# A change to a kernel

A Trainium2 kernel in Tile for eight cores. Each change is traced through the code before it is run; then its result is given, and at the end why.

## The inputs

From the reference program:

~~~python
D_MODEL = 1024
BATCH = 1
SEQ = 1024
DEPTH = 1
GRID_W = 64
HEAD_DIM_A = 128
N_Q_HEADS_A = 8
N_KV_HEADS_A = 2
ROPE_THETA = 10000.0
Q_BLOCK = 128
HEAD_DIM_B = 64
N_HEADS_PER_DIL = 4
DIL_PAIRS = ((128, 1), (512, 4), (2048, 16))
N_HEADS_B = N_HEADS_PER_DIL * len(DIL_PAIRS)
BAND_BLOCK = 64
N_REL_BUCKETS = 32
REL_MAX_DIST = 1024
D_FF = 4 * D_MODEL
D_PLE = 256
NORM_EPS = 1e-6
NEG_INF = -1e30
SPLIT_SIZES = (
    N_Q_HEADS_A * HEAD_DIM_A,
    N_KV_HEADS_A * HEAD_DIM_A,
    N_KV_HEADS_A * HEAD_DIM_A,
    N_HEADS_B * HEAD_DIM_B,
    N_HEADS_B * HEAD_DIM_B,
    N_HEADS_B * HEAD_DIM_B,
    D_MODEL,
    D_MODEL,
)
D_IN_PROJ = sum(SPLIT_SIZES)
kernel_name = "hybrid_gqa_axialrope_dilated_swa_sqrelu_ple"
_drawn_inputs = setup_float32
def setup_float32(seed: int = 0) -> dict:
    key = jax.random.key(0)
    ks = jax.random.split(key, 20)
    f32 = jnp.float32
    def w(k, shape, fan_in):
        return jax.random.normal(k, shape, f32) * (fan_in ** -0.5)
    def gain(k, shape):
        return 1.0 + 0.05 * jax.random.normal(k, shape, f32)
    return {
        "x": jax.random.normal(ks[0], (BATCH, SEQ, D_MODEL), f32),
        "p": jax.random.normal(ks[1], (DEPTH, BATCH, SEQ, D_PLE), f32),
        "norm_mix_g": gain(ks[2], (DEPTH, D_MODEL)),
        "w_in": w(ks[3], (DEPTH, D_MODEL, D_IN_PROJ), D_MODEL),
        "b_gate": 0.02 * jax.random.normal(ks[4], (DEPTH, 2 * D_MODEL), f32),
        "q_norm_g": gain(ks[5], (DEPTH, HEAD_DIM_A)),
        "k_norm_g": gain(ks[6], (DEPTH, HEAD_DIM_A)),
        "rel_bias": 0.5 * jax.random.normal(ks[7], (N_REL_BUCKETS, N_HEADS_B), f32),
        "w_out_a": w(ks[8], (DEPTH, N_Q_HEADS_A * HEAD_DIM_A, D_MODEL), N_Q_HEADS_A * HEAD_DIM_A),
        "w_out_b": w(ks[9], (DEPTH, N_HEADS_PER_DIL * HEAD_DIM_B, D_MODEL), N_HEADS_PER_DIL * HEAD_DIM_B),
        "w_out": w(ks[10], (DEPTH, D_MODEL, D_MODEL), D_MODEL),
        "norm_mlp_g": gain(ks[11], (DEPTH, D_MODEL)),
        "w_ff1": w(ks[12], (DEPTH, D_MODEL, D_FF), D_MODEL),
        "w_ff2": w(ks[13], (DEPTH, D_FF, D_MODEL), D_FF),
        "norm_ple_g": gain(ks[14], (DEPTH, D_MODEL)),
        "w_ple_gate": w(ks[15], (DEPTH, D_MODEL, D_MODEL), D_MODEL),
        "w_ple": w(ks[16], (DEPTH, D_PLE, D_MODEL), D_PLE),
        "final_norm_g": gain(ks[17], (D_MODEL,)),
    }
def setup_float32(seed=0):
    import zlib
    import numpy as np
    out = dict(_drawn_inputs(seed))
    spreads = {}
    factors = {'norm_mix_g': 8.0,
     'b_gate': 8.0,
     'q_norm_g': 8.0,
     'k_norm_g': 8.0,
     'norm_ple_g': 200.0,
     'norm_mlp_g': 6.028,
     'p': 3.615,
     'w_ple_gate': 5.135,
     'w_ple': 3.623}
    for name, (base, spread) in spreads.items():
        noise = np.random.default_rng([zlib.crc32(name.encode()), seed]).standard_normal(out[name].shape)
        drawn = base * np.exp(spread * noise) if base else spread * noise
        out[name] = __import__('jax').numpy.asarray(drawn.astype(out[name].dtype))
    for name, factor in factors.items():
        out[name] = (out[name] * factor).astype(out[name].dtype)
    return out
def setup_inputs():
    return {k: jnp.asarray(v).astype(jnp.bfloat16) for k, v in setup_float32(0).items()}
~~~

## The kernel

This version passes the check below. Lines that stand in the diff are not repeated here, as marked.

~~~python
import math
# ... lines 2 to 7 stand in the diff
ACT = mybir.ActivationFunctionType
ALU = mybir.AluOpType
AX = mybir.AxisListType
EPS = 1e-6
NEG = -1e30
# ... lines 13 to 19 stand in the diff
    n = np.abs(rel)
    large = me + (np.log(np.maximum(n, 1) / me) / math.log(1024 / me) * (nb - me)).astype(np.int32)
    return ret + np.where(n < me, n, np.minimum(large, nb - 1)).astype(np.int32)
def _consts():
    inv = np.power(np.float32(10000.0), -np.arange(0, 64, 2, dtype=np.float32) / np.float32(64))
    rope = np.zeros((8, 128, 2, 128), np.float32)
    for c in range(8):
        r = 8 * np.arange(128) + RHO[c]
        for half, pos in ((0, r // 64), (1, r % 64)):
            ang = pos.astype(np.float32)[:, None] * inv[None, :]
            co, si = np.cos(ang), np.sin(ang)
            b = 64 * half
            rope[c, :, 0, b:b + 32] = co
            rope[c, :, 0, b + 32:b + 64] = co
            rope[c, :, 1, b:b + 32] = -si
            rope[c, :, 1, b + 32:b + 64] = si
    oh = np.zeros((33, 1408), np.float32)
    for v in range(640):
        o = v - 320
        oh[_bucket(np.array(o)) if abs(o) <= 64 else 32, v] = 1
    for v in range(512):
        o = v - 256
        oh[_bucket(np.array(o * 4)) if abs(o) <= 64 else 32, 640 + v] = 1
    for v in range(256):
        d = v - 128
        ok = d % 2 == 0 and abs(d // 2) <= 64
        oh[_bucket(np.array(d // 2 * 16)) if ok else 32, 1152 + v] = 1
    ident = np.concatenate([np.eye(128), np.eye(128)[::-1]], 1).astype(np.float32)
    b16 = ml_dtypes.bfloat16
    return rope.reshape(8, 128, 256), oh.astype(b16), np.ascontiguousarray(ident).astype(b16)
def kernel(tc, ins, outs):
    nc = tc.nc
    pe, dve, act, pool, sp = nc.tensor, nc.vector, nc.scalar, nc.gpsimd, nc.sync
    out = outs[0]
    rope_np, oh_np, id_np = _consts()
    rope_d = nc.inline_tensor(rope_np, name="rope_tab")
    oh_d = nc.inline_tensor(oh_np, name="onehot_tab")
    id_d = nc.inline_tensor(id_np, name="ident_tab")
    def sync_dep(frm, to):
# ... lines 59 to 68 stand in the diff
        cp = es.enter_context(tc.sbuf_pool(name="cst", bufs=1))
        wp = es.enter_context(tc.sbuf_pool(name="wts", bufs=10))
        tp2 = es.enter_context(tc.sbuf_pool(name="tmp2", bufs=2))
        dp = es.enter_context(tc.tile_pool(name="drm", bufs=1, space=bass.MemoryType.DRAM))
        pmm = es.enter_context(tc.psum_pool(name="pmm", bufs=2))
        pS = es.enter_context(tc.psum_pool(name="pS", bufs=2))
        ptp = es.enter_context(tc.psum_pool(name="ptp", bufs=2))
        def mmt(nm="mm"):
            return pmm.tile([128, 512], F32, name=nm, tag="mm")
        def St(nm="S"):
# ... lines 79 to 96 stand in the diff
        dve.tensor_copy(IH[:], ident[:, 0:128])
# ... lines 98 to 124 stand in the diff
            ms = cp.tile([128, w], F32, name=nm + "_ms")
            dve.tensor_scalar(ms[:], ss, 1.0 / n, EPS, ALU.mult, ALU.add)
# ... lines 127 to 147 stand in the diff
            pool.tensor_tensor(tabs[:, n, 0, :], rope[:, 0:128], qkg[:, n, :], ALU.mult)
            gv = qkg[:, n, :].rearrange("p (a b f) -> p a b f", a=2, b=2)
            tv = tabs[:, n, 1, :].rearrange("p (a b f) -> p a b f", a=2, b=2)
            rv = rope[:, 128:256].rearrange("p (a b f) -> p a b f", a=2, b=2)
            for b in range(2):
                pool.tensor_tensor(tv[:, :, b, :], rv[:, :, b, :], gv[:, :, 1 - b, :], ALU.mult)
            if sc != 1.0:
                pool.tensor_scalar(tabs[:, n], tabs[:, n], sc, None, ALU.mult)
        def rope_apply(ps, n, nh, dst, nm):
            a = tp2.tile([128, nh, 128], F32, name=nm + "_a", tag="ropea")
            b = tp2.tile([128, nh, 128], F32, name=nm + "_b", tag="ropeb")
            dve.tensor_tensor(a[:], ps, tabs[:, n, 0, :].unsqueeze(1).to_broadcast([128, nh, 128]), ALU.mult)
            pv = ps.rearrange("p h (a b f) -> p h a b f", a=2, b=2)
            bv = b[:].rearrange("p h (a b f) -> p h a b f", a=2, b=2)
            tv = tabs[:, n, 1, :].rearrange("p (a b f) -> p a b f", a=2, b=2)
            for s in range(2):
                dve.tensor_tensor(bv[:, :, :, s, :], pv[:, :, :, 1 - s, :], tv[:, :, s, :].unsqueeze(1).to_broadcast([128, nh, 2, 32]), ALU.mult)
            return a, b
        kv = mmt("kv")
        for k in range(8):
            pe.matmul(kv[:], lhsT=hT[:, k, :], rhs=w_kv[:, k, :], start=k == 0, stop=k == 7)
        mineA = cp.tile([128, 512], FH, name="mineA")
        ssk = cp.tile([128, 2], F32, name="ssk")
        for g in range(2):
            act.activation(junk[:, 0:128], kv[:, 128 * g:128 * g + 128], ACT.Square, accum_out=ssk[:, g:g + 1])
        act.activation(mineA[:, 256:512], kv[:, 256:512], ACT.Copy)
        rsk = rstd_of(ssk[:], 128, 2, "nk")
        ka, kb_ = rope_apply(kv[:, 0:256].rearrange("p (h d) -> p h d", h=2), 1, 2, None, "kr")
        dve.tensor_tensor(ka[:], ka[:], kb_[:], ALU.add)
        krot = cp.tile([128, 2, 128], FH, name="krot")
        dve.tensor_tensor(krot[:], ka[:], rsk[:].unsqueeze(2).to_broadcast([128, 2, 128]), ALU.mult)
        tk = tpt("tk")
# ... lines 180 to 190 stand in the diff
            for k in range(8):
                pe.matmul(q[:], lhsT=hT[:, k, :], rhs=wq[:, k, :], start=k == 0, stop=k == 7)
            for g in range(4):
                act.activation(junk[:, 0:128], q[:, 128 * g:128 * g + 128], ACT.Square, accum_out=ssq[:, 4 * half + g:4 * half + g + 1])
            qa, qb_ = rope_apply(q[:].rearrange("p (h d) -> p h d", h=4), 0, 4, None, "qr")
            qrot = tp2.tile([128, 4, 128], FH, name="qrot", tag="qrot")
            dve.tensor_tensor(qrot[:], qa[:], qb_[:], ALU.add)
            tq = tpt("tq")
            for g in range(4):
# ... lines 200 to 213 stand in the diff
        def projT(w, ncol, nm):
            ps = mmt(nm)
            for j in range(ncol // 128):
                for k in range(8):
# ... lines 218 to 242 stand in the diff
                m = min(512, n - s)
                bp = mmt("bp")
# ... lines 245 to 275 stand in the diff
            if scale is not None:
                nb = tp2.tile([128, 1], F32, name="negb", tag="negb")
                dve.tensor_tensor(nb[:], nm_[:], scale, ALU.mult)
            else:
                nb = nm_
            P = tp2.tile([128, 1024], FH, name="P", tag="P")
            l = tp2.tile([128, 1], F32, name="l", tag="l")
            act.activation(P[:, 0:w], S[:, 0:w], ACT.Exp, bias=nb[:], scale=scale if scale is not None else 1.0, accum_out=l[:])
            rl = tp2.tile([128, 1], F32, name="rl", tag="rl")
            dve.reciprocal(rl[:], l[:])
            Pn = tp2.tile([128, 1024], FH, name="Pn", tag="Pn")
            dve.tensor_scalar(Pn[:, 0:w], P[:, 0:w], rl[:, 0:1], None, ALU.mult)
            t = tpt("tP")
            for c in range(w // 128):
                pe.transpose(t[:, 128 * c:128 * c + 128], Pn[:, 128 * c:128 * c + 128], IH)
            PT = tp2.tile([128, 1024], FH, name="PT", tag="PT")
            hw = (w // 256) * 128
            dve.tensor_copy(PT[:, 0:hw], t[:, 0:hw])
            act.activation(PT[:, hw:w], t[:, hw:w], ACT.Copy)
            return PT
        oT = cp.tile([128, 8, 128], FH, name="oT")
        for hd in range(8):
            g = hd // 4
            S = St()
            for c in range(2):
                pe.matmul(S[:, 512 * c:512 * c + 512], lhsT=QT[:, hd, :], rhs=gA[:, 4 * c:4 * c + 4, 128 * g:128 * g + 128], start=True, stop=True)
            PT = softmax(S, 1024, rsq[:, hd:hd + 1], "A")
            o = mmt("o")
# ... lines 304 to 311 stand in the diff
                j, po = 2 * jj + hf, 64 * hf
# ... lines 313 to 348 stand in the diff
            for j in range(4):
                for k in range(8):
                    pe.matmul(ya[:, 128 * j:128 * j + 128], lhsT=woa[c][:, k, 128 * j:128 * j + 128], rhs=oT[:, k, :], start=k == 0, stop=k == 7)
            m1 = tp2.tile([128, 512], F32, name="m1", tag="ropea")
            dve.scalar_tensor_tensor(m1[:], tg[:, 4 * c:4 * c + 4, :].rearrange("p a r -> p (a r)"), 1.0, ya[:], ALU.add, ALU.mult)
            yb = mmt("yb")
            for j in range(4):
                for k in range(2):
                    n0 = 512 * c + 128 * j
                    pe.matmul(yb[:, 128 * j:128 * j + 128], lhsT=wob[:, k, n0:n0 + 128], rhs=oTB[:, k, :], start=k == 0, stop=k == 1)
# ... lines 359 to 448 stand in the diff
            sp.dma_start(out=ov[:, b], in_=al[:, :, b, :])
~~~

## The check

Each version is built for the chip and then run in the instruction-level simulator with its race detector on. The run must end, and the outputs must be finite and agree with the reference within bounds. A version can fail by a data race, a semaphore race, a deadlock, NaN or inf, wrong values, a read of memory that it has not written, or a refusal by the build. The simulator fills memory that was never written with NaN and refuses most reads of bytes that still belong to an earlier tile. Tile gives a tile its slot at its first write; tiles of one tag take their slots in the order in which the code first writes them, while other ready work may be reordered; a deadlock over slots is found when the kernel is built. The race detector takes semaphore waits and drains, with what follows from them, as order. Queue order serves between TensorE's matmuls and transposes, except in the row-tile case below; on another engine it does not order a compute instruction's write after an earlier compute instruction's read, whatever the distance. It also counts as data races, when nothing orders them, two engines on one PSUM bank and 32-partition quadrant, reads included; two matmuls from different row tiles of one tiling mode into one bank and quadrant; and two Pool instructions in which different Q7 cores both read or both write the same 16 partitions, the cores being counted from each operand's start partition. A wait on an engine's compute instruction covers its earlier compute instructions. Most reads of SBUF or PSUM bytes last written under another tensor's name are refused, padding included.

## Change 1, to the kernel above

~~~diff
--- before.py
+++ after.py
@@ -2,6 +2,8 @@
 import numpy as np
 import ml_dtypes
 from concourse import mybir, bass
+from concourse.libnrt import TRN2_NUM_CORES_PER_NODE as NODE, PhysicalAddress, get_dma_mask_from_physical, logical_to_physical_core_id
+from concourse.kernels.custom_comms.operand import DstId, remote_transfer
 F32 = mybir.dt.float32
 BF = mybir.dt.bfloat16
 FH = mybir.dt.float16
@@ -13,7 +15,17 @@
 RHO = [4 * (c & 1) + (c >> 1) for c in range(8)]
 CORES = [list(range(8))]
 def input_shard_spec():
-    return {}
+    return {"w_ff1": (None, None, "hbm"), "w_ff2": (None, "hbm", None)}
+def _p2p(tc, cc, slot, dst, src, peer):
+    for arm in tc.SwitchCoreId([mybir.EngineType.Pool], n=2 * NODE):
+        lg = arm.logical % NODE
+        q = lg - lg % 8 + peer(lg % 8)
+        to = logical_to_physical_core_id(q, arm.node_id_4 & 1, trn_type="TRN2")
+        pa = PhysicalAddress.from_phys(to)
+        mask = get_dma_mask_from_physical(arm.pa.phys, to)
+        assert mask == 0xFFFF
+        cc.remote_dma_fused([remote_transfer(dst_ids=[DstId(rid=pa.rid, pnc=pa.pnc)], dma_engine_mask=mask, remote_sem=cc.sems[slot].sem, src=src, dst=dst)])
+    cc.wait_inc(cc.sems[slot], 16, acquire=[dst])
 def _bucket(rel):
     nb, me = 16, 8
     ret = (rel > 0).astype(np.int32) * nb
@@ -59,10 +71,7 @@
         tc.add_manual_dep(frm.ins, to.ins.name, mybir.DependencyInfo(mybir.DependencyClass.Sync, mybir.DependencyReason.DATA), reason="pace")
     spid = sp.partition_id()
     srho = sp.snap((spid % 2) * 4 + spid // 2, min_val=0, max_val=7)
-    apid = act.partition_id()
-    arho = act.snap((apid % 2) * 4 + apid // 2, min_val=0, max_val=7)
-    ar4 = act.snap(apid // 2, min_val=0, max_val=3)
-    ae = act.snap(apid % 2, min_val=0, max_val=1)
+    se = sp.snap(spid % 2, min_val=0, max_val=1)
     import contextlib
     es = contextlib.ExitStack()
     with es:
@@ -79,18 +88,47 @@
             return pS.tile([128, 1024], F32, name=nm, tag="S")
         def tpt(nm="tp", dt=FH):
             return ptp.tile([128, 1024], dt, name=nm, tag="tp")
-        def wload(src, a, b, nm):
+        hist = []
+        def wload(src, a, b, nm, after=None):
             t = wp.tile([128, 4096], BF, name=nm, tag="w")
             v = t[:, 0:a * b].rearrange("p (a b) -> p a b", a=a)
             d = sp.dma_start(out=v, in_=src)
+            if len(hist) >= 3:
+                sync_dep(d, hist[-3])
+            if after is not None:
+                sync_dep(d, after)
+            hist.append(d)
             return v, d
+        gA = cp.tile([128, 8, 512], FH, name="gA", tag="gAh")
+        gB_ = cp.tile([128, 4112], FH, name="gB", tag="gBx")
+        gB = gB_[:, 0:4096].rearrange("p (r f) -> p r f", r=8)
+        pool.memset(gB_[:, 4096:4112], 0.0)
+        rB1 = cp.tile([128, 512], FH, name="rB1")
+        rh2 = cp.tile([128, 8, 128], BF, name="rh2")
+        ry = cp.tile([128, 1024], F32, name="ry")
+        allo = cp.tile([128, 8, 1024], BF, name="allo")
+        cc = es.enter_context(tc.collective(replica_groups=CORES, shared_outs=[gA[:], gB, rB1[:], rh2[:], ry[:], allo[:]], sems=6))
         x_t = cp.tile([128, 1024], BF, name="x_t")
         xr = ins["x"][0].rearrange("(i r) d -> i r d", r=8)
         sp.dma_start(out=x_t[:].unsqueeze(1), in_=xr[:, bass.ds(srho, 1), :])
         w_in = ins["w_in"][0].rearrange("(p k) n -> p k n", k=8)
         w_kv, _ = wload(w_in[:, :, 1024:1536], 8, 512, "w_kv")
+        relb = cp.tile([33, 12], BF, name="relb")
+        pool.memset(relb[32:33, :], NEG)
+        sp.dma_start(out=relb[0:32, :], in_=ins["rel_bias"][:, :])
+        oh = cp.tile([33, 1408], BF, name="oh")
+        sp.dma_start(out=oh[:], in_=oh_d[:, :])
         w_q0, _ = wload(w_in[:, :, 0:512], 8, 512, "w_q0")
         w_q1, _ = wload(w_in[:, :, 512:1024], 8, 512, "w_q1")
+        w_kb0, _ = wload(w_in[:, :, 2304:2816], 8, 512, "w_kb0")
+        vrows = cp.tile([32, 128], BF, name="vrows")
+        sp.dma_start(out=vrows[0:16, :], in_=ins["b_gate"][0].rearrange("(j p) -> j p", p=128))
+        sp.dma_start(out=vrows[16:24, :], in_=ins["norm_mlp_g"][0].rearrange("(j p) -> j p", p=128))
+        sp.dma_start(out=vrows[24:32, :], in_=ins["norm_ple_g"][0].rearrange("(j p) -> j p", p=128))
+        p_t = cp.tile([128, 256], BF, name="p_t")
+        sp.dma_start(out=p_t[:].unsqueeze(1), in_=ins["p"][0, 0].rearrange("(i r) d -> i r d", r=8)[:, bass.ds(srho, 1), :])
+        fgb = cp.tile([128, 1024], BF, name="fgb")
+        sp.dma_start(out=fgb[:], in_=ins["final_norm_g"][:].unsqueeze(0).to_broadcast([128, 1024]))
         ident = cp.tile([128, 256], BF, name="ident")
         act.dma_start(out=ident[:], in_=id_d[:, :])
         IH = cp.tile([128, 128], FH, name="IH")
@@ -98,27 +136,12 @@
         IH = IH[:]
         I, J = ident[:, 0:128], ident[:, 128:256]
         rope = cp.tile([128, 256], F32, name="rope")
-        act.dma_start(out=rope[:].unsqueeze(1), in_=rope_d[:, :, :].rearrange("c i k -> i c k")[:, bass.ds(apid, 1), :])
+        sp.dma_start(out=rope[:].unsqueeze(1), in_=rope_d[:, :, :].rearrange("c i k -> i c k")[:, bass.ds(spid, 1), :])
         gmix = cp.tile([128, 8], BF, name="gmix")
         act.dma_start(out=gmix[:], in_=ins["norm_mix_g"][0].rearrange("(p k) -> p k", k=8))
         qkg = cp.tile([128, 2, 128], BF, name="qkg")
         act.dma_start(out=qkg[:, 0, :], in_=ins["q_norm_g"][0:1, :].partition_broadcast(128) if False else ins["q_norm_g"][0:1, :].to_broadcast([128, 128]))
         act.dma_start(out=qkg[:, 1, :], in_=ins["k_norm_g"][0:1, :].to_broadcast([128, 128]))
-        relb = cp.tile([33, 12], BF, name="relb")
-        pool.memset(relb[32:33, :], NEG)
-        act.dma_start(out=relb[0:32, :], in_=ins["rel_bias"][:, :])
-        oh = cp.tile([33, 1408], BF, name="oh")
-        act.dma_start(out=oh[:], in_=oh_d[:, :])
-        gmlp = cp.tile([128, 8], BF, name="gmlp")
-        act.dma_start(out=gmlp[:], in_=ins["norm_mlp_g"][0].rearrange("(p k) -> p k", k=8))
-        gple = cp.tile([128, 8], BF, name="gple")
-        act.dma_start(out=gple[:], in_=ins["norm_ple_g"][0].rearrange("(p k) -> p k", k=8))
-        bgr = cp.tile([16, 128], BF, name="bgr")
-        act.dma_start(out=bgr[:], in_=ins["b_gate"][0].rearrange("(j p) -> j p", p=128))
-        p_t = cp.tile([128, 256], BF, name="p_t")
-        act.dma_start(out=p_t[:].unsqueeze(1), in_=ins["p"][0, 0].rearrange("(i r) d -> i r d", r=8)[:, bass.ds(arho, 1), :])
-        fgb = cp.tile([128, 1024], BF, name="fgb")
-        act.dma_start(out=fgb[:], in_=ins["final_norm_g"][:].unsqueeze(0).to_broadcast([128, 1024]))
         mhalf = cp.tile([128, 8], F32, name="mhalf")
         pool.memset(mhalf[:], -0.5)
         def rstd_of(ss, n, w, nm):
@@ -127,21 +150,28 @@
             r = cp.tile([128, w], F32, name=nm + "_rs")
             pool.tensor_tensor(r[:], ms[:], mhalf[:, 0:w], ALU.pow)
             return r
-        def transpose_cols(src, g, nm, dt=BF):
-            t = tpt(nm + "_tp", dt)
-            sv = src.rearrange("r (p k) -> r p k", k=8)
-            for k in range(8):
-                pe.transpose(t[:, 128 * k:128 * k + 128], sv[:, :, k], I if dt is BF else IH)
-            o = cp.tile([128, 8, 128], dt, name=nm, tag="hTx")
-            dve.tensor_tensor(o[:], t[:].rearrange("p (k r) -> p k r", k=8), g.unsqueeze(2).to_broadcast([128, 8, 128]), ALU.mult)
-            return o
-        junk = cp.tile([128, 1024], F32, name="junk")
+        def rstd_parts(parts, nm):
+            ms = cp.tile([128, 1], F32, name=nm + "_ms")
+            dve.scalar_tensor_tensor(ms[:], parts[:, 0:1], EPS, parts[:, 1:2], ALU.add, ALU.add)
+            r = cp.tile([128, 1], F32, name=nm + "_rs")
+            pool.tensor_tensor(r[:], ms[:], mhalf[:, 0:1], ALU.pow)
+            return r
+        def transpose_half(o, src, g, half, nm, dt, perm):
+            t = ptp.tile([128, 512], dt, name=nm + "_tp", tag="tp")
+            for k in range(4):
+                kk = 4 * half + k
+                col = src.rearrange("r (p k) -> r p k", k=8)[:, :, kk] if perm else src[:, 128 * kk:128 * kk + 128]
+                pe.transpose(t[:, 128 * k:128 * k + 128], col, I if dt is BF else IH)
+            dve.tensor_tensor(o[:, 4 * half:4 * half + 4, :], t[:].rearrange("p (k r) -> p k r", k=4), g[:, 4 * half:4 * half + 4].unsqueeze(2).to_broadcast([128, 4, 128]), ALU.mult)
+        junk = cp.tile([128, 1024], BF, name="junk")
         ss0 = cp.tile([128, 1], F32, name="ss0")
         act.activation(junk[:], x_t[:], ACT.Square, accum_out=ss0[:])
         rs0 = rstd_of(ss0[:], 1024, 1, "n0")
         h = cp.tile([128, 1024], FH, name="h", tag="hb")
         dve.tensor_scalar(h[:], x_t[:], rs0[:, 0:1], None, ALU.mult)
-        hT = transpose_cols(h[:], gmix[:], "hT", FH)
+        hT = cp.tile([128, 8, 128], FH, name="hT")
+        for half in range(2):
+            transpose_half(hT, h[:], gmix[:], half, "hT", FH, True)
         tabs = cp.tile([128, 2, 2, 128], F32, name="tabs")
         qs = 128.0 ** -0.5
         for n, sc in ((1, 1.0), (0, qs)):
@@ -180,11 +210,9 @@
         for g in range(2):
             pe.transpose(tk[:, 128 * g:128 * g + 128], krot[:, g, :], IH)
         evk = dve.tensor_copy(mineA[:, 0:256], tk[:, 0:256])
-        gA = cp.tile([128, 8, 512], FH, name="gA", tag="gAh")
-        with tc.collective(replica_groups=CORES, shared_outs=[gA[:]], sems=1) as cc:
-            inc = cc.remote_dma_broadcast_einops(gA[:], mineA[:], remote_sem=cc.sems[0], repeat="R p f -> S p R f")
-            cc.wait_inc(cc.sems[0], inc, acquire=[gA[:]])
-        QT = cp.tile([128, 8, 128], FH, name="QT")
+        inc = cc.remote_dma_broadcast_einops(gA[:], mineA[:], remote_sem=cc.sems[0], repeat="R p f -> S p R f")
+        cc.wait_inc(cc.sems[0], inc, acquire=[gA[:]])
+        QT = cp.tile([128, 8, 128], FH, name="QT", tag="QTx")
         ssq = cp.tile([128, 8], F32, name="ssq")
         for half, wq in enumerate((w_q0, w_q1)):
             q = mmt("q")
@@ -200,14 +228,13 @@
                 pe.transpose(tq[:, 128 * g:128 * g + 128], qrot[:, g, :], IH)
             act.activation(QT[:, 4 * half:4 * half + 4, :], tq[:, 0:512].rearrange("p (h r) -> p h r", h=4), ACT.Copy)
         rsq = rstd_of(ssq[:], 128, 8, "nq")
-        w_kb0, d0 = wload(w_in[:, :, 2304:2816], 8, 512, "w_kb0")
-        sync_dep(d0, evk)
+        w_vb0, _ = wload(w_in[:, :, 3072:3584], 8, 512, "w_vb0", after=evk)
         w_kb1, _ = wload(w_in[:, :, 2816:3072], 8, 256, "w_kb1")
-        w_vb0, _ = wload(w_in[:, :, 3072:3584], 8, 512, "w_vb0")
         w_vb1, _ = wload(w_in[:, :, 3584:3840], 8, 256, "w_vb1")
         w_qb0, _ = wload(w_in[:, :, 1536:2048], 8, 512, "w_qb0")
         w_qb1, _ = wload(w_in[:, :, 2048:2304], 8, 256, "w_qb1")
-        mineB = cp.tile([128, 1024], FH, name="mineB")
+        mineB = cp.tile([128, 512], FH, name="mineB")
+        mineB1 = cp.tile([128, 512], FH, name="mineB1")
         kT2 = cp.tile([128, 2, 128], FH, name="kT2")
         v2 = cp.tile([128, 256], FH, name="v2")
         QTB = cp.tile([128, 6, 128], FH, name="QTB")
@@ -218,25 +245,15 @@
                     pe.matmul(ps[:, 128 * j:128 * j + 128], lhsT=w[:, k, 128 * j:128 * j + 128], rhs=hT[:, k, :], start=k == 0, stop=k == 7)
             return ps
         ps = projT(w_kb0, 512, "kb0")
-        act.activation(mineB[:, 512:1024], ps[:], ACT.Copy)
-        ps = projT(w_kb1, 256, "kb1")
-        act.activation(kT2[:], ps[:, 0:256].rearrange("p (a r) -> p a r", a=2), ACT.Copy)
+        act.activation(mineB[:, 256:512], ps[:, 0:256], ACT.Copy)
+        dve.tensor_copy(mineB1[:, 256:512], ps[:, 256:512])
         ps = mmt("vb0")
         for k in range(8):
             pe.matmul(ps[:], lhsT=hT[:, k, :], rhs=w_vb0[:, k, :], start=k == 0, stop=k == 7)
-        evb = act.activation(mineB[:, 0:512], ps[:], ACT.Copy)
-        ps = mmt("vb1")
-        for k in range(8):
-            pe.matmul(ps[:, 0:256], lhsT=hT[:, k, :], rhs=w_vb1[:, k, :], start=k == 0, stop=k == 7)
-        act.activation(v2[:], ps[:, 0:256], ACT.Copy)
-        gB = cp.tile([128, 8, 1024], FH, name="gB", tag="big")
-        with tc.collective(replica_groups=CORES, shared_outs=[gB[:]], sems=1) as cc:
-            inc = cc.remote_dma_broadcast_einops(gB[:], mineB[:], remote_sem=cc.sems[0], repeat="R p f -> S p R f")
-            cc.wait_inc(cc.sems[0], inc, acquire=[gB[:]])
-        ps = projT(w_qb0, 512, "qb0")
-        act.activation(QTB[:, 0:4, :], ps[:].rearrange("p (a r) -> p a r", a=4), ACT.Copy, scale=0.125)
-        ps = projT(w_qb1, 256, "qb1")
-        act.activation(QTB[:, 4:6, :], ps[:, 0:256].rearrange("p (a r) -> p a r", a=2), ACT.Copy, scale=0.125)
+        evb = act.activation(mineB[:, 0:256], ps[:, 0:256], ACT.Copy)
+        dve.tensor_copy(mineB1[:, 0:256], ps[:, 256:512])
+        inc = cc.remote_dma_broadcast_einops(gB, mineB[:], remote_sem=cc.sems[1], repeat="R p f -> S p R f")
+        cc.wait_inc(cc.sems[1], inc, acquire=[gB])
         vec = cp.tile([4, 1408], BF, name="vec")
         for grp, (o, n) in enumerate(((0, 640), (640, 512), (1152, 256))):
             for s in range(0, n, 512):
@@ -245,31 +262,51 @@
                 pe.matmul(bp[0:4, 0:m], lhsT=relb[:, 4 * grp:4 * grp + 4], rhs=oh[:, o + s:o + s + m], start=True, stop=True)
                 act.activation(vec[:, o + s:o + s + m], bp[0:4, 0:m], ACT.Copy)
         vd = dp.tile([4, 1408], BF, name="vd")
-        act.dma_start(out=vd[:, :], in_=vec[:])
-        bias02 = cp.tile([128, 4, 512], BF, name="bias02")
-        bias1 = cp.tile([128, 4, 256], BF, name="bias1")
+        sp.dma_start(out=vd[:, :], in_=vec[:])
+        ps = projT(w_kb1, 256, "kb1")
+        act.activation(kT2[:], ps[:, 0:256].rearrange("p (a r) -> p a r", a=2), ACT.Copy)
+        ps = mmt("vb1")
+        for k in range(8):
+            pe.matmul(ps[:, 0:256], lhsT=hT[:, k, :], rhs=w_vb1[:, k, :], start=k == 0, stop=k == 7)
+        act.activation(v2[:], ps[:, 0:256], ACT.Copy)
+        ps = projT(w_qb0, 512, "qb0")
+        act.activation(QTB[:, 0:4, :], ps[:].rearrange("p (a r) -> p a r", a=4), ACT.Copy, scale=0.125)
+        ps = projT(w_qb1, 256, "qb1")
+        act.activation(QTB[:, 4:6, :], ps[:, 0:256].rearrange("p (a r) -> p a r", a=2), ACT.Copy, scale=0.125)
+        bias02 = cp.tile([128, 4, 512], BF, name="bias02", tag="b02")
+        bias1 = cp.tile([128, 2, 4, 256], BF, name="bias1", tag="b1x")
         vt, vo = vd[:, :].tensor, vd[:, :].offset
         for a in range(4):
-            act.dma_start(out=bias02[32 * a:32 * a + 32, :, 0:384], in_=bass.AP(vt, vo + 8 + 8 * 0 + (0) - arho, [[8, 32], [1408, 4], [1, 384]]))
-        act.dma_start(out=bias02[:, :, 384:512], in_=bass.AP(vt, vo + 1152 + 1, [[1, 128], [1408, 4], [1, 128]]))
-        act.dma_start(out=bias1[:], in_=bass.AP(vt, vo + 640 + 2 - ae, [[2, 128], [1408, 4], [1, 256]]))
+            sp.dma_start(out=bias02[32 * a:32 * a + 32, :, 0:384], in_=bass.AP(vt, vo + 8 - srho, [[8, 32], [1408, 4], [1, 384]]))
+        sp.dma_start(out=bias02[:, :, 384:512], in_=bass.AP(vt, vo + 1152 + 1, [[1, 128], [1408, 4], [1, 128]]))
+        sp.dma_start(out=bias1[:, 0], in_=bass.AP(vt, vo + 640 + 2, [[2, 128], [1408, 4], [1, 256]]))
+        sp.dma_start(out=bias1[:, 1], in_=bass.AP(vt, vo + 640 + 3 - 2 * se, [[2, 128], [1408, 4], [1, 256]]))
         pool.memset(bias02[96:128, :, 0:64], NEG)
         pool.memset(bias02[0:32, :, 320:384], NEG)
+        w_g = [wload(w_in[:, :, 3840 + 512 * c:4352 + 512 * c], 8, 512, f"w_g{c}", after=evb if c == 0 else None)[0] for c in range(2)]
         vdram = dp.tile([1152, 256], FH, name="vdram")
         zt = cp.tile([64, 256], FH, name="zt")
         pool.memset(zt[:], 0.0)
-        act.dma_start(out=vdram[0:64, :], in_=zt[:])
-        act.dma_start(out=vdram[1088:1152, :], in_=zt[:])
+        sp.dma_start(out=vdram[0:64, :], in_=zt[:])
+        sp.dma_start(out=vdram[1088:1152, :], in_=zt[:])
         vv = vdram[64:1088, :].rearrange("(i b a) d -> i b a d", b=2, a=4)
         for b in range(2):
-            act.dma_start(out=vv[:, b], in_=gB[:].rearrange("p (a b) f -> p a b f", b=2)[:, :, b, 0:256])
-        V0 = cp.tile([128, 9, 256], FH, name="V0")
-        act.dma_start(out=V0[:], in_=vdram[:, :].rearrange("(w p) d -> p w d", p=128))
-        K1 = cp.tile([128, 2, 256], FH, name="K1")
-        V1 = cp.tile([128, 2, 256], FH, name="V1")
-        gBp = gB[:].rearrange("p (a b) f -> p a b f", b=2)
-        act.dma_start(out=K1[:].unsqueeze(1), in_=gBp[:, bass.ds(ar4, 1), :, 768:1024])
-        act.dma_start(out=V1[:].unsqueeze(1), in_=gBp[:, bass.ds(ar4, 1), :, 256:512])
+            sp.dma_start(out=vv[:, b], in_=gB.rearrange("p (a b) f -> p a b f", b=2)[:, :, b, 0:256])
+        w_g.append(wload(w_in[:, :, 3840 + 1024:4352 + 1024], 8, 512, "w_g2")[0])
+        V0 = cp.tile([128, 9, 256], FH, name="V0", tag="V0x")
+        sp.dma_start(out=V0[:], in_=vdram[:, :].rearrange("(w p) d -> p w d", p=128))
+        w_g.append(wload(w_in[:, :, 3840 + 1536:4352 + 1536], 8, 512, "w_g3")[0])
+        bgp = tpt("bgp", BF)
+        pe.transpose(bgp[:, 0:32], vrows[:], ident[0:32, 0:32])
+        bg = cp.tile([128, 16], F32, name="bg")
+        dve.tensor_scalar(bg[:], bgp[:, 0:16], 0.5, None, ALU.mult)
+        gcol = cp.tile([128, 16], BF, name="gcol")
+        dve.tensor_copy(gcol[:], bgp[:, 16:32])
+        tg = cp.tile([128, 16, 128], FH, name="tg", tag="tgx")
+        def gate(c):
+            ps = projT(w_g[c], 512, "gt")
+            for j in range(4):
+                act.activation(tg[:, 4 * c + j, :], ps[:, 128 * j:128 * j + 128], ACT.Tanh, bias=bg[:, 4 * c + j:4 * c + j + 1], scale=0.5)
         def softmax(S, w, scale, nm):
             nm_ = tp2.tile([128, 1], F32, name="negm", tag="negm")
             dve.tensor_reduce(nm_[:], S[:, 0:w], axis=AX.X, op=ALU.max, negate=True)
@@ -304,8 +341,17 @@
             for R in range(8):
                 pe.matmul(o[:, 0:128], lhsT=gA[:, R, 256 + 128 * g:384 + 128 * g], rhs=PT[:, 128 * R:128 * R + 128], start=R == 0, stop=R == 7)
             dve.tensor_copy(oT[:, hd, :], o[:, 0:128])
+            if hd % 2 == 1:
+                gate(hd // 2)
+        _p2p(tc, cc, 2, rB1[:], mineB1[:], lambda r: r ^ 1)
+        w_oa = ins["w_out_a"][0].rearrange("(k p) n -> p k n", p=128)
+        w_ob = ins["w_out_b"][0].rearrange("(k p) n -> p k n", p=128)
+        woa = [wload(w_oa[:, :, 512 * c:512 * c + 512], 8, 512, f"w_oa{c}")[0] for c in range(2)]
+        wob, _ = wload(w_ob, 2, 1024, "w_ob")
+        w_o = ins["w_out"][0].rearrange("(k p) n -> p k n", p=128)
+        wo = [wload(w_o[:, :, 512 * c:512 * c + 512], 8, 512, f"w_o{c}")[0] for c in range(2)]
+        wpl, _ = wload(ins["w_ple"][0].rearrange("(p k) n -> p k n", k=2), 2, 1024, "w_pl")
         oTB = cp.tile([128, 2, 128], FH, name="oTB")
-        gBt, gBo = gB[:].tensor, gB[:].offset
         for jj in range(2):
             o = mmt("oB")
             for hf in range(2):
@@ -313,36 +359,23 @@
                 S = St()
                 ps_ = slice(po, po + 64)
                 pe.matmul(S[:, 0:512], lhsT=J, rhs=bias02[:, j, :], start=True, stop=False)
-                pe.matmul(S[:, 512:768], lhsT=J, rhs=bias1[:, j, :].rearrange("p (i h) -> p h i", h=2), start=True, stop=False)
+                pe.matmul(S[:, 512:768], lhsT=J, rhs=bias1[:, :, j, :].rearrange("p s (i h) -> p s i h", h=2)[:, :, :, 0], start=True, stop=False)
                 pe.matmul(S[:, 384:512], lhsT=QTB[ps_, 4 + jj, :], rhs=kT2[ps_, jj, :], start=False, stop=False)
-                pe.matmul(S[:, 512:768], lhsT=QTB[ps_, 2 + jj, :], rhs=K1[ps_, :, 128 * jj:128 * jj + 128], start=False, stop=True)
+                for hh, src in enumerate((mineB1, rB1)):
+                    pe.matmul(S[:, 512 + 128 * hh:640 + 128 * hh], lhsT=QTB[ps_, 2 + jj, :], rhs=src[ps_, 256 + 128 * jj:384 + 128 * jj], start=False, stop=hh == 1)
                 for a in range(4):
-                    base = gB[ps_, 0, 512 + 128 * jj + 32 * a - 8:512 + 128 * jj + 32 * a - 7]
-                    rhs = bass.AP(base.tensor, base.offset, [list(base.ap[0]), [1, 48], [1024, 2], [2048, 4]])
+                    base = gB_[ps_, 256 + 128 * jj + 32 * a - 8:256 + 128 * jj + 32 * a - 7]
+                    rhs = bass.AP(base.tensor, base.offset, [list(base.ap[0]), [1, 48], [512, 2], [1024, 4]])
                     pe.matmul(S[32 * a:32 * a + 32, 0:384], lhsT=QTB[ps_, jj, 32 * a:32 * a + 32], rhs=rhs, start=False, stop=True)
                 PT = softmax(S, 768, None, "B")
                 hs = slice(64 * j, 64 * j + 64)
                 pe.matmul(o[ps_, 0:128], lhsT=v2[:, hs], rhs=PT[:, 384:512], start=True, stop=False)
                 for hh in range(2):
-                    pe.matmul(o[ps_, 0:128], lhsT=V1[:, hh, hs], rhs=PT[:, 512 + 128 * hh:640 + 128 * hh], start=False, stop=False)
+                    pe.matmul(o[ps_, 0:128], lhsT=(mineB1, rB1)[hh][:, hs], rhs=PT[:, 512 + 128 * hh:640 + 128 * hh], start=False, stop=False)
                 for a in range(4):
                     for u in range(3):
                         pe.matmul(o[ps_, 32 * a:32 * a + 32], lhsT=V0[:, 2 * a + u, hs], rhs=PT[:, 128 * u + 32 * a:128 * u + 32 * a + 32], start=False, stop=(a == 3 and u == 2))
             dve.tensor_copy(oTB[:, jj, :], o[:, 0:128])
-        bgp = tpt("bgp", BF)
-        pe.transpose(bgp[:, 0:16], bgr[:], ident[0:16, 0:16])
-        bg = cp.tile([128, 16], F32, name="bg")
-        dve.tensor_scalar(bg[:], bgp[:, 0:16], 0.5, None, ALU.mult)
-        tg = cp.tile([128, 16, 128], FH, name="tg")
-        for c in range(4):
-            wg, _ = wload(w_in[:, :, 3840 + 512 * c:4352 + 512 * c], 8, 512, f"w_g{c}")
-            ps = projT(wg, 512, "gt")
-            for j in range(4):
-                act.activation(tg[:, 4 * c + j, :], ps[:, 128 * j:128 * j + 128], ACT.Tanh, bias=bg[:, 4 * c + j:4 * c + j + 1], scale=0.5)
-        w_oa = ins["w_out_a"][0].rearrange("(k p) n -> p k n", p=128)
-        w_ob = ins["w_out_b"][0].rearrange("(k p) n -> p k n", p=128)
-        woa = [wload(w_oa[:, :, 512 * c:512 * c + 512], 8, 512, f"w_oa{c}")[0] for c in range(2)]
-        wob, _ = wload(w_ob, 2, 1024, "w_ob")
         mT = cp.tile([128, 8, 128], FH, name="mT")
         for c in range(2):
             ya = mmt("ya")
@@ -359,90 +392,98 @@
             m2 = tp2.tile([128, 512], F32, name="m2", tag="ropeb")
             dve.scalar_tensor_tensor(m2[:], tg[:, 8 + 4 * c:12 + 4 * c, :].rearrange("p a r -> p (a r)"), 1.0, yb[:], ALU.add, ALU.mult)
             dve.tensor_tensor(mT[:, 4 * c:4 * c + 4, :].rearrange("p a r -> p (a r)"), m1[:], m2[:], ALU.add)
-        w_o = ins["w_out"][0].rearrange("(k p) n -> p k n", p=128)
-        xm = cp.tile([128, 1024], F32, name="xm")
-        xmb = cp.tile([128, 1024], BF, name="xmb", tag="hb")
-        for c in range(2):
-            wo, _ = wload(w_o[:, :, 512 * c:512 * c + 512], 8, 512, f"w_o{c}")
-            ps = mmt("xo")
-            for k in range(8):
-                pe.matmul(ps[:], lhsT=mT[:, k, :], rhs=wo[:, k, :], start=k == 0, stop=k == 7)
-            cs = slice(512 * c, 512 * c + 512)
-            dve.scalar_tensor_tensor(xm[:, cs], ps[:], 0.5, x_t[:, cs], ALU.mult, ALU.add)
-            act.activation(xmb[:, cs], xm[:, cs], ACT.Copy)
-        ss1 = cp.tile([128, 1], F32, name="ss1")
-        act.activation(junk[:], xm[:], ACT.Square, accum_out=ss1[:])
-        rs1 = rstd_of(ss1[:], 1024, 1, "n1")
-        rs1q = cp.tile([128, 1], F32, name="rs1q")
-        dve.tensor_tensor(rs1q[:], rs1[:], rs1[:], ALU.mult)
-        h2T = transpose_cols(xmb[:], gmlp[:], "h2T")
-        w1 = ins["w_ff1"][0].rearrange("(p k) n -> p k n", k=8)
-        hid = cp.tile([128, 32, 128], BF, name="hid", tag="gAh")
-        for c in range(8):
-            wf, _ = wload(w1[:, :, 512 * c:512 * c + 512], 8, 512, f"w_f1{c}")
-            ps = mmt("f1")
-            for j in range(4):
-                for k in range(8):
-                    pe.matmul(ps[:, 128 * j:128 * j + 128], lhsT=wf[:, k, 128 * j:128 * j + 128], rhs=h2T[:, k, :], start=k == 0, stop=k == 7)
-            r = tp2.tile([128, 512], F32, name="relu", tag="relu")
-            act.activation(r[:], ps[:], ACT.Relu)
-            dve.scalar_tensor_tensor(hid[:, 4 * c:4 * c + 4, :].rearrange("p a r -> p (a r)"), ps[:], 0.0, r[:], ALU.max, ALU.mult)
-        w2 = ins["w_ff2"][0].rearrange("(f p) n -> p f n", p=128)
-        y = St("y")
-        for c in range(8):
-            wf, _ = wload(w2[:, 4 * c:4 * c + 4, :], 4, 1024, f"w_f2{c}")
-            for f in range(4):
-                for n in range(2):
-                    pe.matmul(y[:, 512 * n:512 * n + 512], lhsT=hid[:, 4 * c + f, :], rhs=wf[:, f, 512 * n:512 * n + 512], start=(c == 0 and f == 0), stop=(c == 7 and f == 3))
-        x3 = cp.tile([128, 1024], F32, name="x3")
-        x3b = cp.tile([128, 1024], BF, name="x3b", tag="hb")
-        for c in range(2):
-            cs = slice(512 * c, 512 * c + 512)
-            dve.scalar_tensor_tensor(x3[:, cs], y[:, cs], rs1q[:, 0:1], xm[:, cs], ALU.mult, ALU.add)
-            act.activation(x3b[:, cs], x3[:, cs], ACT.Copy)
-        ss2 = cp.tile([128, 1], F32, name="ss2")
-        act.activation(junk[:], x3[:], ACT.Square, accum_out=ss2[:])
-        rs2 = rstd_of(ss2[:], 1024, 1, "n2")
-        rs2h = cp.tile([128, 1], F32, name="rs2h")
-        dve.tensor_scalar(rs2h[:], rs2[:], 0.5, None, ALU.mult)
         tpp = tpt("tpp", BF)
         pv = p_t[:].rearrange("r (p k) -> r p k", k=2)
         for k in range(2):
             pe.transpose(tpp[:, 128 * k:128 * k + 128], pv[:, :, k], I)
         pT = cp.tile([128, 2, 128], BF, name="pT")
         dve.tensor_copy(pT[:], tpp[:, 0:256].rearrange("p (k r) -> p k r", k=2))
-        wpl, _ = wload(ins["w_ple"][0].rearrange("(p k) n -> p k n", k=2), 2, 1024, "w_pl")
-        plps = []
+        xm = cp.tile([128, 1024], F32, name="xm")
+        xmb = cp.tile([128, 1024], BF, name="xmb", tag="hb")
+        h2T = cp.tile([128, 8, 128], BF, name="h2T")
+        ss1 = cp.tile([128, 2], F32, name="ss1")
+        for c in range(2):
+            ps = mmt("xo")
+            for k in range(8):
+                pe.matmul(ps[:], lhsT=mT[:, k, :], rhs=wo[c][:, k, :], start=k == 0, stop=k == 7)
+            cs = slice(512 * c, 512 * c + 512)
+            dve.scalar_tensor_tensor(xm[:, cs], ps[:], 0.5, x_t[:, cs], ALU.mult, ALU.add)
+            act.activation(xmb[:, cs], xm[:, cs], ACT.Copy)
+            transpose_half(h2T, xmb[:], gcol[:, 0:8], c, "h2T", BF, False)
+        _p2p(tc, cc, 3, rh2[:], h2T[:], lambda r: r ^ 1)
+        for c in range(2):
+            act.activation(junk[:, 0:512], xm[:, 512 * c:512 * c + 512], ACT.Square, scale=1.0 / 32, accum_out=ss1[:, c:c + 1])
+        rs1 = rstd_parts(ss1, "n1")
+        rs1q = cp.tile([128, 1], F32, name="rs1q")
+        dve.tensor_tensor(rs1q[:], rs1[:], rs1[:], ALU.mult)
+        w1 = ins["w_ff1"][0].rearrange("(k p) n -> p k n", p=128)
+        w2 = ins["w_ff2"][0].rearrange("(f p) n -> p f n", p=128)
+        wf1 = [wload(w1[:, :, 512 * c:512 * c + 512], 8, 512, f"w_f1{c}")[0] for c in range(4)]
+        wf2 = [wload(w2[:, 4 * c:4 * c + 4, :], 4, 1024, f"w_f2{c}")[0] for c in range(4)]
+        wpg_v = ins["w_ple_gate"][0].rearrange("(k p) n -> p k n", p=128)
+        wpg = [wload(wpg_v[:, :, 512 * c:512 * c + 512], 8, 512, f"w_pg{c}")[0] for c in range(2)]
+        hid = cp.tile([128, 2, 16, 128], BF, name="hid", tag="gAh")
+        for who, c in ((0, 0), (0, 1), (1, 0), (1, 1), (0, 2), (1, 2), (0, 3), (1, 3)):
+            src = rh2 if who else h2T
+            ps = mmt("f1")
+            for j in range(4):
+                for k in range(8):
+                    pe.matmul(ps[:, 128 * j:128 * j + 128], lhsT=wf1[c][:, k, 128 * j:128 * j + 128], rhs=src[:, k, :], start=k == 0, stop=k == 7)
+            r = tp2.tile([128, 512], F32, name="relu", tag="ropea")
+            act.activation(r[:], ps[:], ACT.Relu)
+            dve.scalar_tensor_tensor(hid[:, who, 4 * c:4 * c + 4, :].rearrange("p a r -> p (a r)"), ps[:], 0.0, r[:], ALU.max, ALU.mult)
+        plh = cp.tile([128, 1024], F32, name="plh", tag="b1x")
         for c in range(2):
             ps = mmt("pl")
             for k in range(2):
                 pe.matmul(ps[:], lhsT=pT[:, k, :], rhs=wpl[:, k, 512 * c:512 * c + 512], start=k == 0, stop=k == 1)
-            pl = cp.tile([128, 512], F32, name=f"pl{c}")
-            dve.tensor_copy(pl[:], ps[:])
-            plps.append(pl)
-        h3T = transpose_cols(x3b[:], gple[:], "h3T")
-        wpg_v = ins["w_ple_gate"][0].rearrange("(p k) n -> p k n", k=8)
-        x4 = cp.tile([128, 1024], F32, name="x4")
+            act.activation(plh[:, 512 * c:512 * c + 512], ps[:], ACT.Copy, scale=0.5)
+        yp = St("yp")
+        for f in range(16):
+            for n in range(2):
+                pe.matmul(yp[:, 512 * n:512 * n + 512], lhsT=hid[:, 1, f, :], rhs=wf2[f // 4][:, f % 4, 512 * n:512 * n + 512], start=f == 0, stop=f == 15)
+        ysend = cp.tile([128, 1024], F32, name="ysend", tag="gBx")
+        dve.tensor_copy(ysend[:, 0:512], yp[:, 0:512])
+        act.activation(ysend[:, 512:1024], yp[:, 512:1024], ACT.Copy)
+        _p2p(tc, cc, 4, ry[:], ysend[:], lambda r: r ^ 1)
+        xp = cp.tile([128, 1024], F32, name="xp", tag="V0x")
+        dve.scalar_tensor_tensor(xp[:], ry[:], rs1q[:, 0:1], xm[:], ALU.mult, ALU.add)
+        y = St("y")
+        x3 = cp.tile([128, 1024], F32, name="x3", tag="b02")
+        x3b = cp.tile([128, 1024], BF, name="x3b", tag="hb")
+        h3T = cp.tile([128, 8, 128], BF, name="h3T")
+        ss2 = cp.tile([128, 2], F32, name="ss2")
+        for n in range(2):
+            cs = slice(512 * n, 512 * n + 512)
+            for f in range(16):
+                pe.matmul(y[:, cs], lhsT=hid[:, 0, f, :], rhs=wf2[f // 4][:, f % 4, cs], start=f == 0, stop=f == 15)
+            dve.scalar_tensor_tensor(x3[:, cs], y[:, cs], rs1q[:, 0:1], xp[:, cs], ALU.mult, ALU.add)
+            act.activation(x3b[:, cs], x3[:, cs], ACT.Copy)
+            transpose_half(h3T, x3b[:], gcol[:, 8:16], n, "h3T", BF, False)
+            act.activation(junk[:, 0:512], x3[:, cs], ACT.Square, scale=1.0 / 32, accum_out=ss2[:, n:n + 1])
+        rs2 = rstd_parts(ss2, "n2")
+        rs2h = cp.tile([128, 1], F32, name="rs2h")
+        dve.tensor_scalar(rs2h[:], rs2[:], 0.5, None, ALU.mult)
+        x4 = cp.tile([128, 1024], F32, name="x4", tag="tgx")
+        ss3 = cp.tile([128, 2], F32, name="ss3")
+        pgs = [mmt("pg0"), mmt("pg1")]
+        for kk in range(2):
+            for c in range(2):
+                for k in range(4 * kk, 4 * kk + 4):
+                    pe.matmul(pgs[c][:], lhsT=h3T[:, k, :], rhs=wpg[c][:, k, :], start=k == 0, stop=k == 7)
         for c in range(2):
-            wpg, _ = wload(wpg_v[:, :, 512 * c:512 * c + 512], 8, 512, f"w_pg{c}")
             cs = slice(512 * c, 512 * c + 512)
-            ps = mmt("pg")
-            for k in range(8):
-                pe.matmul(ps[:], lhsT=h3T[:, k, :], rhs=wpg[:, k, :], start=k == 0, stop=k == 7)
             t = tp2.tile([128, 512], F32, name="tanh", tag="ropea")
-            act.activation(t[:], ps[:], ACT.Tanh, scale=rs2h[:, 0:1])
+            act.activation(t[:], pgs[c][:], ACT.Tanh, scale=rs2h[:, 0:1])
             gp = tp2.tile([128, 512], F32, name="gp", tag="ropeb")
-            dve.scalar_tensor_tensor(gp[:], t[:], 1.0, plps[c][:], ALU.add, ALU.mult)
-            dve.scalar_tensor_tensor(x4[:, cs], gp[:], 0.5, x3[:, cs], ALU.mult, ALU.add)
-        ss3 = cp.tile([128, 1], F32, name="ss3")
-        act.activation(junk[:], x4[:], ACT.Square, accum_out=ss3[:])
-        rs3 = rstd_of(ss3[:], 1024, 1, "n3")
-        ob = cp.tile([128, 1024], BF, name="ob")
+            dve.scalar_tensor_tensor(gp[:], t[:], 1.0, plh[:, cs], ALU.add, ALU.mult)
+            dve.tensor_tensor(x4[:, cs], gp[:], x3[:, cs], ALU.add)
+            act.activation(junk[:, 0:512], x4[:, cs], ACT.Square, scale=1.0 / 32, accum_out=ss3[:, c:c + 1])
+        rs3 = rstd_parts(ss3, "n3")
+        ob = cp.tile([128, 1024], BF, name="ob", tag="QTx")
         dve.scalar_tensor_tensor(ob[:], x4[:], rs3[:, 0:1], fgb[:], ALU.mult, ALU.mult)
-        allo = cp.tile([128, 8, 1024], BF, name="allo", tag="big")
-        with tc.collective(replica_groups=CORES, shared_outs=[allo[:]], sems=1) as cc:
-            inc = cc.remote_dma_broadcast_einops(allo[:], ob[:], remote_sem=cc.sems[0], repeat="R p f -> S p R f")
-            cc.wait_inc(cc.sems[0], inc, acquire=[allo[:]])
+        inc = cc.remote_dma_broadcast_einops(allo[:], ob[:], remote_sem=cc.sems[5], repeat="R p f -> S p R f")
+        cc.wait_inc(cc.sems[5], inc, acquire=[allo[:]])
         ov = out[0].rearrange("(i b a) d -> i b a d", b=2, a=4)
         al = allo[:].rearrange("p (a b) f -> p a b f", b=2)
         for b in range(2):
~~~

### Trace

1. Hunks in order.
- Imports, `input_shard_spec` and `_p2p`: FF weights halved, point-to-point sends on Pool.
- Registers: `arho`, `ar4`, `ae` go, `se` on SP comes.
- `wload`: pacing on `hist[-3]`.
- One collective, six semaphores, six shared outputs; `gA` has tag `gAh`, `gB_` has `gBx` and 16 pad columns.
- Loads move from ACT to SP; the bias and gain vectors go through `vrows`.
- `transpose_half`, `rstd_parts`, bf16 `junk`.
- K/V of group 0 are broadcast, of group 1 swapped with the pair peer (`mineB1`, `rB1`).
- Bias tables, gates inside the A head loop, and weight prefetch.
- FF split over the pair through `rh2`, `ysend` and `ry`; tail reordered; tags `V0x`, `b02`, `b1x`, `tgx`, `QTx` reused.

2. Semaphores. Broadcasts use 0, 1 and 5; `_p2p` uses 2, 3 and 4. Can one wait be met by another transfer's increments? Each index has one transfer and one wait. For a swap, `assert mask == 0xFFFF` gives sixteen engines, and the Trainium skill's DMA page has each participating engine add one after its data, so `wait_inc(..., 16, ...)` means all landed. `lambda r: r ^ 1` is an involution: each core has one sender.

3. Remote writes against local use. `rB1`, `rh2`, `ry` and `allo` own their tags and are each received once, so no second send can overwrite an unread one. `hid` takes the slot of `gA`, and `ysend` that of `gB_`. Both follow the waits on semaphores 0 and 1, so no peer still writes there, and their local readers are ordinary accessors. Could the collective, open to the end, hold those slots? The printed lines show no access to `gA` or `gB` after the heads; what the context's exit does is not shown, and stays a risk, not a finding.

4. Pad. Base is `256 + 128*jj + 32*a - 8`, with `[1,48]`, `[512,2]`, `[1024,4]`. First trip jj=0, a=0: 248 to 295 in rank 0. Middle, jj=0, a=2: 312 to 359. Last, jj=1, a=3: 472+47+512+3072 = 4103. Is 4096 to 4103 ever written? `pool.memset(gB_[:, 4096:4112], 0.0)` writes it, same tile. Spill into another rank's V is finite, and the two `NEG` memsets on `bias02` mask the ends. Rank stride 512 fits `"R p f -> S p R f"` with 512 columns.

5. Group 1. The old code took ranks 2(c//2) and 2(c//2)+1: own and r^1. Old bias for rank parity h began at 2-ae+h. Own h=ae gives 2; peer h=1-ae gives 3-2ae. The new lines use `640 + 2` and `640 + 3 - 2 * se`. The largest column read by the matmul is 3+254+254 = 511, inside the 512-wide group; column 512 is loaded but is skipped by `[:, :, :, 0]`. Scores, bias and V all use order own, peer. `mineB1` holds V at 0:256 and K at 256:512, which the slices match.

6. PSUM sharing. After `projT(w_kb0...)`, ACT reads `ps[:, 0:256]` and DVE `ps[:, 256:512]`: one bank, all quadrants. Does that collide? They are accesses of one tile from two engines, and Tile serialises a same-bank pair within a tensor; the same holds for `vb0`. In `yp`, DVE reads the first bank and ACT the second. In `y`, half 0 is read while PE writes the other bank. `pgs` are two tiles, so their interleaved groups do not clear each other's bits. In S bank two, `start=True` covers all 256 columns and both 128-column adds follow it with `start=False`.

7. PSUM slots: `pmm` 2, `pS` 4, `ptp` 2 banks, eight in all. `pg0` and `pg1` need both `pmm` slots; their first writes are in creation order, and the earlier `pl` tiles are drained by ACT alone.

8. Weight slots, ten. Load 10 is `w_g0`, 11 takes `w_kv`, 14 takes `w_kb0`, 20 (`w_f10`) takes `w_g0`, 24 takes `w_oa0`, 28 takes `w_o1`, 29 takes `w_f10`. Is there a cycle? `w_pg1` on SP waits for the PE work on `w_f10`, which is loaded earlier. `hist[-3]` points backward. `w_vb0` waits on `evk`, whose rope, weights and x precede it. `w_g2` may wait behind the `vdram` stores, which need the second broadcast; that needs only `w_vb0` and `w_kb0`. `gate(2)` is later still. No edge goes forward.

9. Pool blocks at each receive. The sends are ahead of the waits, and each send's source comes from PE, ACT and DVE work that needs no later Pool work. `rs1` follows receive 3, but `h2T` does not use it. `rs1q` is first needed at `xp`, after receive 4, whose `ysend` is unscaled. The pairs cannot lock.

10. FF arithmetic. With halves, w1 has 2048 columns: four loads of 512; w2 has 16 blocks, four loads of four. The core applies its half to `h2T` and `rh2`, sends the peer's partial, and adds `ry`. Squared ReLU scales by rstd squared, which is `rs1q`. That "hbm" means a half per core of a pair is not printed, but the shapes fit only that.

11. Gains. `vrows` rows 16:24 and 24:32 transpose to `bgp[:, 16:32]`, so column k of `gcol` holds features 128k+p, matching unpermuted `transpose_half` and the `(k p)` weights. `gmix` keeps `(p k)` with `True`. `1.0 / 32` inside Square gives sums over 1024, and `rstd_parts` adds EPS once. `plh` carries the former 0.5 factor.

12. Tag reuse. `xp` 4096 after `V0` 4608; `x3` after `bias02`, 4096 each; `plh` after `bias1`, 4096 each; `x4` after `tg`, 4096 each; `ob` after `QT`, 2048 each; `hid` after `gA`, 8192 each. Each later tile is fully written before its whole-range read: `x3` by halves, `hid` over eight (who, c) pairs.

13. Space: named constant tiles total about 99.9 kB, weights 81,920, `tmp2` about 22.8 kB, small tiles about 1 kB: near 205.7 kB against about 208 KiB. It fits by roughly 7 kB.

14. Forecast: no fault follows from the printed lines. The riskiest access is the window ending at 4103, closed by the pad memset. The residual risk is the long-lived collective around reused slots. A pass is expected.

Verdict before the run: it passes the check (chance of passing: 77 in 100).

### Result

The version passed the check.

## Why change 1 passed

A near version deadlocked:

~~~text
concourse.bass_interp.DeadlockException: Deadlock detected!
Core 0, ins I-129, InstDMACopy from kernel.py::95 deadlocked waiting for instruction I-140, InstDMACopy from kernel.py::95 to complete in instruction I-129
Core 0, ins I-136, InstDMACopy from kernel.py::95 deadlocked waiting for instruction I-283, InstDMACopy from kernel.py::95 to complete in instruction I-136
Core 0, ins I-193, InstMatmult from kernel.py::198 deadlocked waiting for instruction I-129, InstDMACopy from kernel.py::95 to complete in instruction I-193
Core 0, ins I-194, InstMatmult from kernel.py::198 deadlocked waiting for instruction I-129, InstDMACopy from kernel.py::95 to complete in instruction I-194
[cut]
~~~

From that version to this one:

~~~diff
--- before.py
+++ after.py
@@ -95,7 +95,7 @@
             d = sp.dma_start(out=v, in_=src)
             if len(hist) >= 3:
-                sync_dep(hist[-3], d)
+                sync_dep(d, hist[-3])
             if after is not None:
-                sync_dep(after, d)
+                sync_dep(d, after)
             hist.append(d)
             return v, d
~~~

The easiest break was the pacing inside `wload`. `sync_dep(frm, to)` calls `tc.add_manual_dep(frm.ins, to.ins.name, ...)`. The argument names alone do not settle which side waits; the message of the near version, called as `sync_dep(hist[-3], d)`, shows that the first argument waits for the second. The earlier `sync_dep(d0, evk)`, which passed, agrees with this but would not prove it alone, since nothing printed shows that the reverse order would fail there. So `sync_dep(d, hist[-3])` makes a new load wait for a load three earlier, and `sync_dep(d, after)` makes it wait for finished compute. Both edges point backward in issue order.

With the arguments swapped, an earlier load waits for a later one. The message shows this: I-129 waits for I-140, and I-136 for I-283, all copies from `wload`. Likely these are `w_kv` waiting for `w_kb0` and `w_q0` waiting for `w_vb0`; the message prints no tile names. All are first writes of tiles of tag `w`, and tiles of one tag take their slots in the order in which the code first writes them. By that order the later load sits behind the one that waits for it. Matmuls I-193 and I-194 starve on I-129. The swapped `after` line would also make `evk` wait for `w_vb0`; the printed part of the message does not reach that edge.

The pass shows nothing about a chip run (not run).

The trace in hindsight. The forecast was right. Step 8 decided it: "`hist[-3]` points backward" and "No edge goes forward" are true, and its load numbers recount correctly. It assumed which argument of `sync_dep` waits, which the printed kernel does not settle, so the deciding point was only partly closed.

Step 9 is false in "Pool blocks at each receive": `wait_inc` by default executes nothing and holds no engine; this core's later accesses to the buffers in `acquire=`, and the end of the kernel, wait for the count.

The result settles the doubt in step 3 about the long-lived collective around reused slots, for the simulator. The space sum in step 13 recounts. Step 10 rested on an unprinted meaning of "hbm".

To carry over. When a change adds manual dependencies to pace loads on one queue, establish which argument waits from the call's definition or from a message that names the waiter, since a passing call may pass either way, then check that each load waits only for something issued earlier.
